# A change to a kernel

A Trainium2 kernel in Tile. Each change is traced through the code before it is run; then its result is given, and at the end why.

## The inputs

From the reference program:

~~~python
D_MODEL = 1024
BATCH = 1
SEQ = 256
DEPTH = 1
N_HEADS = 8
HEAD_DIM = 64
ATTN_WIDTH = N_HEADS * HEAD_DIM
MOBA_BLOCK = 256
MOBA_TOPK = 3
Q_CHUNK = 64
ROPE_THETA = 500000.0
ROT_DIM = HEAD_DIM // 4
CONV_GROUPS = 8
CONV_WIDTH = 512
CONV_K = 3
D_FF = 2816
FFN_CONV_K = 3
GATE_WIDTH = 2 * D_MODEL
IN_WIDTH = 3 * ATTN_WIDTH + 3 * CONV_WIDTH + GATE_WIDTH
DEEPNORM_ALPHA = (2.0 * DEPTH) ** 0.25
DEEPNORM_BETA = (8.0 * DEPTH) ** -0.25
LN_EPS = 1e-5
kernel_name = "hybrid_moba_shortconv_convffn_deepnorm"
_drawn_inputs = setup_inputs
def setup_inputs(seed: int = 0) -> dict:
    key = jax.random.key(seed)
    ks = jax.random.split(key, 16)
    f32 = jnp.float32
    nrm = lambda k, shape, s: jax.random.normal(k, shape, f32) * s
    return {
        "x": jax.random.normal(ks[0], (BATCH, SEQ, D_MODEL), f32),
        "positions": jnp.broadcast_to(jnp.arange(SEQ, dtype=jnp.int32), (BATCH, SEQ)),
        "w_in": nrm(ks[1], (DEPTH, D_MODEL, IN_WIDTH), D_MODEL ** -0.5),
        "b_gate": nrm(ks[2], (DEPTH, GATE_WIDTH), 0.1),
        "w_attn_out": nrm(ks[3], (DEPTH, ATTN_WIDTH, D_MODEL), ATTN_WIDTH ** -0.5),
        "conv_w_mix": nrm(ks[4], (DEPTH, CONV_K, CONV_WIDTH), CONV_K ** -0.5),
        "w_conv_out": nrm(ks[5], (DEPTH, CONV_WIDTH, D_MODEL), CONV_WIDTH ** -0.5),
        "w_o": nrm(ks[6], (DEPTH, D_MODEL, D_MODEL), DEEPNORM_BETA * D_MODEL ** -0.5),
        "ln1_g": 1.0 + nrm(ks[7], (DEPTH, D_MODEL), 0.02),
        "ln1_b": nrm(ks[8], (DEPTH, D_MODEL), 0.02),
        "w_up": nrm(ks[9], (DEPTH, D_MODEL, 2 * D_FF), D_MODEL ** -0.5),
        "conv_w_ffn": nrm(ks[10], (DEPTH, FFN_CONV_K, 2 * D_FF), FFN_CONV_K ** -0.5),
        "w_down": nrm(ks[11], (DEPTH, D_FF, D_MODEL), DEEPNORM_BETA * D_FF ** -0.5),
        "ln2_g": 1.0 + nrm(ks[12], (DEPTH, D_MODEL), 0.02),
        "ln2_b": nrm(ks[13], (DEPTH, D_MODEL), 0.02),
    }
def setup_inputs(seed=0):
    import zlib
    import numpy as np
    out = dict(_drawn_inputs(seed))
    spreads = {}
    factors = {'b_gate': 5.188, 'ln1_g': 2.749, 'ln1_b': 2.867, 'ln2_g': 2.891, 'ln2_b': 2.747}
    for name, (base, spread) in spreads.items():
        noise = np.random.default_rng([zlib.crc32(name.encode()), seed]).standard_normal(out[name].shape)
        drawn = base * np.exp(spread * noise) if base else spread * noise
        out[name] = __import__('jax').numpy.asarray(drawn.astype(out[name].dtype))
    for name, factor in factors.items():
        out[name] = (out[name] * factor).astype(out[name].dtype)
    return out
~~~

## The kernel

This version passes the check below. Parts that the changes do not touch are left out, as marked.

~~~python
import math
from contextlib import ExitStack
import concourse.bass as bass
import concourse.tile as tile
from concourse import mybir
from concourse._compat import with_exitstack
F32 = mybir.dt.float32
F32R = mybir.dt.float32r
BF16 = mybir.dt.bfloat16
I32 = mybir.dt.int32
AF = mybir.ActivationFunctionType
ALU = mybir.AluOpType
P = 128
S = 256
D = 1024
KT = D // P
H = 8
HD = 64
AW = 512
CW = 512
# ... lines 21 to 29 left out
TWO_PI = 6.283185307179586
PI_LO = 3.1415925
MAGIC = 12582912.0
def two_pi_parts(n, bits):
    parts, rest = [], TWO_PI
    for _ in range(n):
        e = math.floor(math.log2(rest))
        q = 2.0 ** (e - bits + 1)
        c = math.floor(rest / q) * q
        parts.append(c)
        rest -= c
# ... lines 41 to 48 stand in the diff
    order = []
    for c in range(1, GROUPS):
        order.append(("u", c))
        if c in DOWN_AFTER:
            order.append(("d", DOWN_AFTER.index(c)))
    done = sum(kind == "d" for kind, _ in order)
    return order + [("d", d) for d in range(done, GROUPS)]
DOWN_AFTER = (3, 5, 7, 9)
FFN_ORDER = ffn_order()
def plan():
    chunks, units, first = [], [], {}
    def chunk(*us):
        c, off = len(chunks), 0
        chunks.append([])
        for k, n, blocks in us:
            chunks[c].append(len(units))
            units.append((c, off, k, n, blocks))
            off += k * n
        assert off <= CHUNK
    def mark(name):
        first[name] = len(units)
    def cols(w, c0):
# ... lines 71 to 85 stand in the diff
        mark(("g", pr))
        cols("w_in", OFF_G + pr * 256)
    for half in range(2):
        for nm in ("ao", "co"):
            mark((nm, half))
            chunk(*[(4, 256, [(nm, 0, 4, half * 512 + u * 256, half * 512 + u * 256 + 256)]) for u in range(2)])
    mark("wo")
    for k in range(0, 8, 2):
        rows("w_o", k)
    for kind, c in [("u", 0)] + FFN_ORDER:
        mark((kind, c))
        if kind == "d":
            rows("w_dn", 2 * c)
            continue
# ... lines 100 to 104 left out
def transfers(chunks, units):
    out, at = [], 0
# ... lines 107 to 116 left out
def layer_kernel(ctx: ExitStack, tc: tile.TileContext, x, wpack, cpack, ln1_g, ln1_b, ln2_g, ln2_b, out):
    nc = tc.nc
    cst = ctx.enter_context(tc.tile_pool(name="cst", bufs=1))
    big = ctx.enter_context(tc.tile_pool(name="big", bufs=1))
    wp = ctx.enter_context(tc.tile_pool(name="wp", bufs=1))
    tmp = ctx.enter_context(tc.tile_pool(name="tmp", bufs=1))
    psum = ctx.enter_context(tc.tile_pool(name="psum", bufs=4, space=bass.MemoryType.PSUM))
    single = ExitStack()
    ps_pool = single.enter_context(tc.tile_pool(name="ps", bufs=4, space=bass.MemoryType.PSUM))
    ctx.enter_context(tc.manual_schedule())
    def acc_bank(name):
        return psum.tile([P, 512], F32, tag="acc", name=name)
# ... lines 129 to 143 stand in the diff
            t = wp.tile([P, CHUNK], F32, tag="raw", name=f"raw{i}", bufs=RAW_BUFS)
# ... lines 145 to 152 stand in the diff
    def split_start(u):
        issue_dma(units[u]["chunk"] + RAW_BUFS - 1)
        alloc(u, "h", "wh")
        alloc(u, "l", "wl")
    def split_h(u):
        issue_dma(units[u]["chunk"] + RAW_BUFS - 1)
        alloc(u, "h", "wh")
        nc.scalar.activation(units[u]["h"], raw_of(u), AF.Copy)
    def split_l(u):
        alloc(u, "l", "wl")
        nc.vector.tensor_tensor(units[u]["l"], raw_of(u), units[u]["h"].bitcast(F32), op=ALU.subtract)
    def raw_of(u):
        un = units[u]
        k, n = un["shape"]
        return raws[un["chunk"]][:, un["off"]:un["off"] + k * n].rearrange("p (k n) -> p k n", k=k)
    def split_part(u, k0, k1, eng=None):
        un = units[u]
        hl_split(un["h"][:, k0:k1], un["l"][:, k0:k1], raw_of(u)[:, k0:k1], eng)
    def split(u, eng=None):
        if u < len(units) and units[u]["h"] is None:
            split_start(u)
            split_part(u, 0, units[u]["shape"][0], eng)
    def hl_split(h, l, src, eng=None):
        nc.scalar.activation(h, src, AF.Copy)
        (eng or nc.vector).tensor_tensor(l, src, h.bitcast(F32), op=ALU.subtract)
# ... lines 178 to 196 left out
    PCOL = [slice(0, 128), slice(128, 384)]
    neghalf = cst.tile([P, 1], F32, name="neghalf")
    nc.gpsimd.memset(neghalf, -0.5)
    neghalf2 = cst.tile([P, 1], F32, name="neghalf2")
    invf = cst.tile([P, 8], F32, name="invf")
    for i, f in enumerate(INV_FREQ):
        nc.gpsimd.memset(invf[:, i:i + 1], f)
    consts = cst.tile([P, 162], F32, name="consts")
    nc.sync.dma_start(consts, cpack)
    posi = consts[:, 160:162].bitcast(I32)
    xT = big.tile([P, KT, 2, S], F32R, tag="xT", name="xT")
    xh, xl = xT[:, :, 0], xT[:, :, 1]
    def w_ffn(tap, j):
        return consts[:, tap * 44 + j:tap * 44 + j + 1]
    def bias_gate(j):
        return consts[:, 132 + j:133 + j]
# ... lines 213 to 237 stand in the diff
        nc.tensor.matmul(o, al, bh, start=False, stop=stop)
    def unit_rows(u, k0, banks, ah, al, first, last, ts=(0, 1)):
        un = units[u]
        nk = un["shape"][0]
        for t in ts:
            for k in range(nk):
                mm3(banks[t], ah[:, k0 + k, t * P:(t + 1) * P], al[:, k0 + k, t * P:(t + 1) * P],
                    un["h"][:, k, :], un["l"][:, k, :], first and k == 0, last and k == nk - 1)
    def unit_cols(u, o, bh, bl, n0=0):
        un = units[u]
        nk = un["shape"][0]
        for k in range(nk):
            wh, wl = un["h"][:, k, n0:n0 + P], un["l"][:, k, n0:n0 + P]
            nc.tensor.matmul(o, wh, bh[:, k, :], start=k == 0, stop=False)
            nc.tensor.matmul(o, wh, bl[:, k, :], start=False, stop=False)
            nc.tensor.matmul(o, wl, bh[:, k, :], start=False, stop=k == nk - 1)
    def unit_cols_wide(u, bank, b):
        un = units[u]
        nk = un["h"].shape[1]
        for k in range(nk):
            nc.tensor.matmul(bank, un["h"][:, k, :], b[:, k].rearrange("p a s -> p (a s)"), start=k == 0, stop=False)
        for k in range(nk):
            nc.tensor.matmul(bank[:, 0:S], un["l"][:, k, :], b[:, k, 0], start=False, stop=k == nk - 1)
    LA = 4
    cur = {"u": 0}
    def ahead(u):
        for v in range(cur["u"], u + LA + 1):
            split(v)
        cur["u"] = max(cur["u"], u + LA + 1)
# ... lines 267 to 275 stand in the diff
        nc.vector.transpose(out.rearrange("p q g i -> p g q i"), rows.rearrange("p (g q j) -> p g q j", g=4, j=32))
    qk = big.tile([P, 2, 2, AW], F32, tag="rows", name="qk")
    qks = big.tile([P, 2, QUADS, 2, 4, 32], F32, tag="x", name="qks")
    qkT = big.tile([P, 2, KT, S], F32R, tag="b16", name="qkT")
    vpt = big.tile([P, 3584], F32R, tag="c16", name="vpt")
    vp = vpt[:, 0:2048].rearrange("p (t g e d) -> p t g e d", t=2, g=4, e=4)
    PT = vpt[:, 2048:3584].rearrange("p (a j n) -> p a j n", a=2, j=2)
    aT = big.tile([P, 2, 4, S], F32R, tag="d8", name="aT")
    yT = big.tile([P, 2, 4, S], F32R, tag="e8", name="yT")
    TN = {}
    def rope(t):
        xv = qk[:, t].rearrange("p a (h d) -> p (a h) d", d=HD)[:, :, 0:16].rearrange("p h (i f) -> p h i f", i=2)
        a = scratch([P, 16, 2, 8], f"ra{t}")
        b = scratch([P, 16, 2, 8], f"rb{t}")
        co = cs[:, 0, t][:, None, None, :].to_broadcast([P, 16, 2, 8])
        si = cs[:, 1, t][:, None, None, :].to_broadcast([P, 16, 2, 8])
        nc.vector.tensor_tensor(a, xv, co, op=ALU.mult)
        nc.vector.tensor_tensor(b, xv, si, op=ALU.mult)
        nc.vector.tensor_tensor(xv[:, :, 0, :], a[:, :, 0, :], b[:, :, 1, :], op=ALU.subtract)
        nc.vector.tensor_tensor(xv[:, :, 1, :], a[:, :, 1, :], b[:, :, 0, :], op=ALU.add)
    def qk_turn(t):
# ... lines 297 to 312 stand in the diff
        return qkT[:, a, 2 * n:2 * n + 2, :].rearrange("p f (b i) -> p f b i", i=32)
    def qk_high(n):
        nc.scalar.activation(qk_part(0, n), qkl(n), AF.Copy)
    def qk_low(n):
        nc.vector.tensor_tensor(qk_part(1, n), qkl(n), qk_part(0, n).bitcast(F32), op=ALU.subtract)
    SB, SM, PR = {}, {}, {}
    def scores(ps):
        for p in ps:
            SB[p] = [ps_bank(f"s{p}_{j}") for j in range(2)]
        for p in ps:
            for t in range(2):
                n = (t + 1) * P
                for a, b in ((0, 0), (0, 1), (1, 0)):
                    for j in range(2):
                        hs = slice(j * HD, (j + 1) * HD)
                        nc.tensor.matmul(SB[p][j][:, t * 256:t * 256 + n], qkT[hs, a, p, t * P:(t + 1) * P],
                                         qkT[hs, b, 4 + p, 0:n], start=a + b == 0, stop=a == 1)
    def masked(p):
        st = tmp.tile([P, 16], F32, tag="st", name=f"st{p}", bufs=4)
        sm = scratch([P, 2, 384], f"sm{p}", tag="pr", bufs=PR_BUFS)
        for t in range(2):
            for j in range(2):
                nc.vector.tensor_tensor_reduce(
                    out=sm[:, j, PCOL[t]], in0=SB[p][j][:, t * 256:t * 256 + P * (t + 1)], in1=MASK[t], scale=SCALE,
                    scalar=-3.0e38, op0=ALU.add, op1=ALU.max, accum_out=st[:, 2 * t + j:2 * t + j + 1])
        nc.vector.tensor_scalar(st[:, 4:8], st[:, 0:4], -1.0, None, op0=ALU.mult)
        SM[p] = (sm, st)
    def exps(p):
        sm, st = SM[p]
        for t in range(2):
            for j in range(2):
                i = 2 * t + j
                nc.scalar.activation(sm[:, j, PCOL[t]], sm[:, j, PCOL[t]], AF.Exp, bias=st[:, 4 + i:5 + i],
                                     accum_out=st[:, 8 + i:9 + i])
        PR[p] = (sm, st)
    def normalize(p):
        pr, st = PR[p]
        nc.vector.reciprocal(st[:, 12:16], st[:, 8:12])
# ... lines 351 to 360 stand in the diff
    def probs_write(p):
        d = turned.tile([P, QUADS, 192], F32, tag="pt", name=f"pd{p}")
# ... lines 363 to 369 stand in the diff
                              d.rearrange("(b j) q r -> j b q r", b=QUADS)[:, :, q])
        TN["pl", p] = land.rearrange("p b m i -> p m b i")
    def probs_part(a):
        return PT[:, a].rearrange("p j (m b i) -> p (j m) b i", m=3, i=32)
    def probs_high(p):
        nc.scalar.activation(probs_part(0), TN["pl", p], AF.Copy)
    def probs_low(p):
        nc.vector.tensor_tensor(probs_part(1), TN.pop(("pl", p)), probs_part(0).bitcast(F32), op=ALU.subtract)
    def attend(p):
        PR[p, "o"] = [ps_bank(f"av{p}_{j}") for j in range(2)]
        for j in range(2):
            b = PR[p, "o"][j]
            v = [vp[:, t, p, 2 * j:2 * j + 2].rearrange("p e d -> p (e d)") for t in range(2)]
            nc.tensor.matmul(b.rearrange("p (a q) -> p a q", a=2), v[0], PT[:, :, j, 0:256], start=True, stop=False)
            nc.tensor.matmul(b.rearrange("p (a q) -> p a q", a=2)[:, :, 128:256], v[1], PT[:, :, j, 256:384],
                             start=False, stop=True)
    def attend_act(p):
        PR[p, "c"] = scratch([P, 2, S], f"ac{p}")
        for j in range(2):
            hs, ls = slice(j * HD, (j + 1) * HD), slice((1 - j) * HD, (2 - j) * HD)
            nc.scalar.activation(PR[p, "c"][hs, 0], PR[p, "o"][j][hs, S:2 * S], AF.Copy)
            nc.scalar.activation(PR[p, "c"][hs, 1], PR[p, "o"][j][ls, 0:S], AF.Copy)
    def attend_dve(p):
        c = PR[p, "c"]
# ... lines 394 to 447 stand in the diff
                                 start=k == 0 and p == 0, stop=k == KT - 1 and p == 2)
    split_start(1)
    issue_dma(RAW_BUFS - 1)
    nc.vector.tensor_copy(xh[:, 0, :], raws[0][:, 0:S])
# ... lines 452 to 479 stand in the diff
        CB["h"] = [scratch([P, CW], f"ch{t}") for t in range(2)]
        for t in range(2):
            nc.scalar.activation(CB["h"][t], GB["h"][t], AF.Copy)
    def conv_z(t):
        if t == 0:
            CB["s"] = big.tile([P, 2, 2, QUADS, 4, 32], F32, tag="x", name="convs")
        z = CB["h"][t]
        nc.vector.tensor_tensor(z, GB["c"][t], z, op=ALU.mult)
        turn512(CB["s"][:, 0, t], z)
    def conv_b(t):
        turn512(CB["s"][:, 1, t], GB["b"][t])
    def conv_write(n):
        d = turned.tile([2, P, 512], F32, tag="cv", name=f"cvd{n}")
        CB["d", n] = d
        nc.sync.dma_start(d.rearrange("t p n -> p t n"), CB["s"][:, n].rearrange("p t q g i -> p t (q g i)"))
    def conv_read(n):
        if n == 0:
            CB["l"] = big.tile([P, 2, 2 * QUADS, 4, 32], F32, tag="rows", name="convl")
        dv = CB.pop(("d", n)).rearrange("t (b j) (q r) -> j (t b) q r", b=QUADS, q=QUADS)
        for q in range(QUADS):
            nc.sync.dma_start(CB["l"][32 * q:32 * q + 32, n].rearrange("j b g i -> j b (g i)"), dv[:, :, q])
# ... lines 501 to 511 stand in the diff
    def mix_low(h):
        part = [yT[:, a, 2 * h:2 * h + 2].rearrange("p g (b i) -> p g b i", i=32) for a in range(2)]
        nc.vector.tensor_tensor(part[1], CB["l"][:, 0].rearrange("p b g i -> p g b i")[:, 2 * h:2 * h + 2],
                                part[0].bitcast(F32), op=ALU.subtract)
    GB = {}
    gates = None
    def gate(j):
        nc.scalar.activation(gates[:, j % 8, j // 8, :], GB.pop(("s", j)), AF.Sigmoid, bias=bias_gate(j))
    def gate_act(j):
        GB["s", j] = scratch([P, S], f"gs{j}")
# ... lines 522 to 597 stand in the diff
        GB[j] = acc_bank(f"g{j}")
# ... lines 599 to 612 stand in the diff
        nc.gpsimd.dma_start(ln1[:, i, :], bass.AP(tensor=g.tensor, offset=g.offset, ap=[[0, P], [1, D]]))
    mT = big.tile([P, 2, KT, S], F32R, tag="c16", name="mT")
    M = {}
    def mix(i, bank):
        t = scratch([P, 2, S], f"m{i}")
        nc.vector.tensor_tensor(t, gates[:, i], bank.rearrange("p (a t) -> p a t", a=2), op=ALU.mult)
        nc.vector.tensor_tensor(t[:, 0], t[:, 0], t[:, 1], op=ALU.add)
        M[i] = t[:, 0]
    def mix_hl(i):
        hl_split(mT[:, 0, i, :], mT[:, 1, i, :], M.pop(i))
    for half in range(2):
        for e in range(2):
            ua, uc = U[("ao", half)] + e, U[("co", half)] + e
# ... lines 626 to 645 left out
    def norm_first(r, mv, ln, cs):
        nc.vector.scalar_tensor_tensor(r[:, cs], r[:, cs], mv[:, 0:1], ln[:, 0, cs], op0=ALU.subtract, op1=ALU.mult)
    x1 = big.tile([P, 2, D], F32, tag="rows", name="x1")
    x1T = big.tile([P, KT, 2, S], F32R, tag="xT", name="x1T")
    def residual(t, nh, bank, res, r, stats, piece, c0, c1):
        nc.vector.scalar_tensor_tensor(r[:, c0:c1], res[:, t, c0:c1], ALPHA, bank[:, c0 - nh * 512:c1 - nh * 512],
                                       op0=ALU.mult, op1=ALU.add)
        nc.vector.bn_stats(stats[:, piece, :], r[:, c0:c1])
    def norm1(t, r, stats):
        mv = norm_stats(r, stats, 2)
        for c in range(2):
            cc = slice(c * 512, (c + 1) * 512)
            norm_apply(x1[:, t, cc], r[:, cc], mv, ln1[:, 0, cc], ln1[:, 1, cc])
    def wo_rows(k, t, banks, nhs=(0, 1)):
        un = units[U["wo"] + k]
# ... lines 661 to 666 stand in the diff
    for k in range(8):
        for v in range(cur["u"], min(U["wo"] + k + LA + 1, U["u", 0] + 1)):
            split(v)
            cur["u"] = v + 1
        wo_rows(k, 0, banks)
        if k < 2:
            mix_hl(6 + k)
    for nh in range(2):
        residual(0, nh, banks[nh], xr, r1[0], st1[0], nh, nh * 512, nh * 512 + 512)
    norm1(0, r1[0], st1[0])
    nc.scalar.activation(neghalf2, neghalf, AF.Silu)
    banks = [acc_bank(f"o1{nh}") for nh in range(2)]
# ... lines 679 to 684 left out
    def x1_transpose(t, cs=(0, 1)):
# ... lines 686 to 700 left out
    stg = big.tile([P, 2, 2, QUADS, 4, 32], F32, tag="d8", name="stg")
    uts = big.tile([P, 2, 2 * QUADS, 4, 32], F32, tag="x", name="uts")
    UT, FF, DR, reads = {}, {}, {}, {}
    def exchange(c):
        d = turned.tile([2, P, 512], F32, tag="u", name=f"ud{c}")
        UT[c] = uts[:, c % 2]
        DR[c] = d
        TURN.dma_start(d.rearrange("t p n -> p t n"), stg[:, c % 2].rearrange("p t q g i -> p t (q g i)"))
    def collect(c):
        dv = DR.pop(c).rearrange("t (b j) (q r) -> j (t b) q r", b=QUADS, q=QUADS)
        for q in range(QUADS):
            TURN.dma_start(UT[c][32 * q:32 * q + 32].rearrange("j b g i -> j b (g i)"), dv[:, :, q])
    def unit_of(i, a):
        return UT[i // 2][:, :, 2 * a + i % 2, :]
    def conv_act(i, a):
        j = a * NP + i
# ... lines 717 to 723 stand in the diff
                                       op0=ALU.mult, op1=ALU.add)
        nc.vector.scalar_tensor_tensor(rows_of(FF["c", i][:, a]), unit_of(i, a), w_ffn(2, j), rows_of(sec[:, 0:S]),
                                       op0=ALU.mult, op1=ALU.add)
    def glu_act(i):
        FF["s", i] = scratch([P, S], f"fs{i}")
        nc.scalar.activation(FF["s", i], FF["c", i][:, 0], AF.Silu)
    def glu_dve(i):
        FF["f", i] = scratch([P, S], f"ff{i}")
        nc.gpsimd.tensor_tensor(FF["f", i], FF.pop(("s", i)), FF.pop(("c", i))[:, 1], op=ALU.mult)
    def high_act(i):
        nc.scalar.activation(f_tile(i)[:, 0, :], FF["f", i], AF.Copy)
# ... lines 735 to 740 stand in the diff
            for a in range(2):
                pending.append((at, i, 1.0, lambda i=i, a=a: conv_act(i, a), lambda i=i, a=a: conv_dve(i, a)))
            pending.append((at, i, 0.45, lambda i=i: glu_act(i), lambda i=i: glu_dve(i)))
            pending.append((at, i, 0.45, lambda i=i: high_act(i), lambda i=i: low_dve(i)))
    residual(1, 0, banks[0], xr, r1[1], st1[1], 0, 0, 512)
    x1_transpose(0)
    for k in range(4, 8):
        wo_rows(k, 1, banks, (1,))
    residual(1, 1, banks[1], xr, r1[1], st1[1], 1, 512, 1024)
    norm1(1, r1[1], st1[1])
    cur["u"] = U["u", 0] + 4
    u0 = U["u", 0]
# ... lines 753 to 775 left out
    def down(i, ts=(0, 1), nhs=(0, 1)):
        un = units[U["d", i // 2] + i % 2]
# ... lines 778 to 783 left out
    def down_part(i, bank, c):
        un = units[U["d", i // 2] + i % 2]
# ... lines 786 to 795 left out
    def slot(k, budget=1.5):
        if k in reads:
            collect(reads.pop(k))
        items = take(k, budget)
        for item in items:
# ... lines 801 to 808 left out
        for item in items:
# ... lines 810 to 863 left out
def packed(inputs):
# ... lines 865 to 868 left out
    chunks, units, _ = plan()
    rows = np.zeros((len(chunks), P, CHUNK), np.float32)
    for c, off, k, n, blocks in units:
# ... lines 872 to 895 left out
~~~

## The check

Each version is built for the chip and then run in the instruction-level simulator with its race detector on. The run must end, and the outputs must be finite and agree with the reference within bounds. A version can fail by a data race, a semaphore race, a deadlock, NaN or inf, wrong values, a read of memory that it has not written, or a refusal by the build. The simulator fills memory that was never written with NaN and refuses most reads of bytes that still belong to an earlier tile. Tile gives a tile its slot at its first write; tiles of one tag take their slots in the order in which the code first writes them, while other ready work may be reordered; a deadlock over slots is found when the kernel is built. The race detector takes semaphore waits and drains, with what follows from them, as order. Queue order serves between TensorE's matmuls and transposes, except in the row-tile case below; on another engine it does not order a compute instruction's write after an earlier compute instruction's read, whatever the distance. It also counts as data races, when nothing orders them, two engines on one PSUM bank and 32-partition quadrant, reads included; two matmuls from different row tiles of one tiling mode into one bank and quadrant; and two Pool instructions in which different Q7 cores both read or both write the same 16 partitions, the cores being counted from each operand's start partition. A wait on an engine's compute instruction covers its earlier compute instructions. Most reads of SBUF or PSUM bytes last written under another tensor's name are refused, padding included.

## Change 1, to the kernel above

~~~diff
--- before.py
+++ after.py
@@ -41,8 +41,8 @@
     parts.append(rest)
     return parts
 CHUNK = 2048
-PIECES = {0: (0, 256, 768, 1280, 1792), 1: (0, 768, 1792)}
-OFF_B, OFF_C, OFF_H, OFF_G = 3 * AW, 3 * AW + CW, 3 * AW + 2 * CW, 3 * AW + 3 * CW
+PIECES = {0: (0, 256, 768, 1280), 1: (0, 768, 1280)}
+OFF_V, OFF_B, OFF_C, OFF_H, OFF_G = 2 * AW, 3 * AW, 3 * AW + CW, 3 * AW + 2 * CW, 3 * AW + 3 * CW
 TAIL = 8
 GROUPS = NP // 2
 def ffn_order():
@@ -71,15 +71,13 @@
         chunk(*[(8, P, [(w, 0, 8, c0 + u * P, c0 + (u + 1) * P)]) for u in range(2)])
     def rows(w, k):
         chunk(*[(1, D, [(w, k + u, k + u + 1, 0, D)]) for u in range(2)])
-    mark("qkv")
+    mark("qk")
     for k in range(KT):
-        chunk((1, S, [("xT", k, k + 1, 0, S)]),
-              (2, 512, [("w_in", k, k + 1, 0, 1024)]),
-              (1, 512, [("w_in", k, k + 1, 1024, 1536)]))
+        chunk((1, S, [("xT", k, k + 1, 0, S)]), (2, 512, [("w_in", k, k + 1, 0, 1024)]))
     def wide(w, c0):
         for half in range(2):
             chunk(*[(2, 512, [(w, k, k + 2, c0, c0 + 512)]) for k in (4 * half, 4 * half + 2)])
-    for off in (OFF_H, OFF_C, OFF_B):
+    for off in (OFF_V, OFF_H, OFF_C, OFF_B):
         mark(off)
         wide("w_in", off)
     for pr in range(8):
@@ -129,15 +127,13 @@
     def ps_bank(name):
         return ps_pool.tile([P, 512], F32, tag="ps", name=name)
     def scratch(shape, name, bufs=None, tag="scr"):
-        return tmp.tile(shape, F32, tag=tag, name=name, bufs=bufs or 7)
-    xr = big.tile([P, 2, D], F32, tag="x", name="xr")
-    RAW_BUFS, HL_BUFS, PR_BUFS = 3, 9, 5
+        return tmp.tile(shape, F32, tag=tag, name=name, bufs=bufs or 6)
+    RAW_BUFS, HL_BUFS, PR_BUFS = 3, 9, 4
     TURN = nc.sync
     chunks, plan_units, U = plan()
     blocks = transfers(chunks, plan_units)
     units = [dict(chunk=c, off=off, shape=(k, n), h=None, l=None) for c, off, k, n, _ in plan_units]
     raws = []
-    XR_CHUNK = 20
     def issue_dma(c):
         while len(raws) <= c and len(raws) < len(chunks):
             i = len(raws)
@@ -145,8 +141,6 @@
             raws.append(t)
             for a, b, off in blocks[i]:
                 nc.sync.dma_start(t[:, a:b], wpack[off:off + P * (b - a)].rearrange("(p n) -> p n", p=P))
-            if i == XR_CHUNK:
-                nc.sync.dma_start(xr, x[0].rearrange("(t p) d -> p t d", p=P))
     def alloc(u, part, tag):
         k, n = units[u]["shape"]
         units[u][part] = wp.tile([P, k, n], F32R, tag=tag, name=f"{tag}{u}", bufs=HL_BUFS)
@@ -213,25 +207,33 @@
     def w_mix(tap, j):
         return consts[:, 148 + tap * 4 + j:149 + tap * 4 + j]
     cs = cst.tile([P, 2, 2, 8], F32, name="cs")
-    def rope_tables():
-        posf = cst.tile([P, 2], F32, name="posf")
-        nc.vector.tensor_copy(posf, posi)
-        ang = cst.tile([P, 2, 8], F32, name="ang")
-        nc.vector.tensor_tensor(ang, posf[:, :, None].to_broadcast([P, 2, 8]),
-                                invf[:, None, :].to_broadcast([P, 2, 8]), op=ALU.mult)
-        n = cst.tile([P, 2, 2, 8], F32, name="nrev")
-        r = cst.tile([P, 2, 2, 8], F32, name="rrem")
-        for f, ph in ((0, 0.25), (1, 0.0)):
-            nc.vector.tensor_scalar(n[:, f], ang, 1.0 / TWO_PI, ph, op0=ALU.mult, op1=ALU.add)
-        nc.vector.tensor_scalar(n, n, MAGIC, MAGIC, op0=ALU.add, op1=ALU.subtract)
+    RT = {}
+    def rope_tables(step):
+        if step == 0:
+            posf = cst.tile([P, 2], F32, name="posf")
+            nc.vector.tensor_copy(posf, posi)
+            RT["a"] = cst.tile([P, 2, 8], F32, name="ang")
+            nc.vector.tensor_tensor(RT["a"], posf[:, :, None].to_broadcast([P, 2, 8]),
+                                    invf[:, None, :].to_broadcast([P, 2, 8]), op=ALU.mult)
+            RT["n"] = cst.tile([P, 2, 2, 8], F32, name="nrev")
+            RT["r"] = cst.tile([P, 2, 2, 8], F32, name="rrem")
+        ang, n, r = RT["a"], RT["n"], RT["r"]
         parts = two_pi_parts(6, 4)
-        for f in range(2):
-            nc.vector.scalar_tensor_tensor(r[:, f], n[:, f], -parts[0], ang, op0=ALU.mult, op1=ALU.add)
-        for c in parts[1:]:
-            nc.vector.scalar_tensor_tensor(r, n, -c, r, op0=ALU.mult, op1=ALU.add)
-        nc.vector.tensor_scalar(r[:, 0], r[:, 0], math.pi / 2, None, op0=ALU.add)
-        nc.vector.tensor_scalar(r, r, PI_LO, -PI_LO, op0=ALU.min, op1=ALU.max)
-        nc.scalar.activation(cs, r, AF.Sin)
+        if step == 0:
+            for f, ph in ((0, 0.25), (1, 0.0)):
+                nc.vector.tensor_scalar(n[:, f], ang, 1.0 / TWO_PI, ph, op0=ALU.mult, op1=ALU.add)
+            nc.vector.tensor_scalar(n, n, MAGIC, MAGIC, op0=ALU.add, op1=ALU.subtract)
+        elif step == 1:
+            for f in range(2):
+                nc.vector.scalar_tensor_tensor(r[:, f], n[:, f], -parts[0], ang, op0=ALU.mult, op1=ALU.add)
+            for c in parts[1:3]:
+                nc.vector.scalar_tensor_tensor(r, n, -c, r, op0=ALU.mult, op1=ALU.add)
+        else:
+            for c in parts[3:]:
+                nc.vector.scalar_tensor_tensor(r, n, -c, r, op0=ALU.mult, op1=ALU.add)
+            nc.vector.tensor_scalar(r[:, 0], r[:, 0], math.pi / 2, None, op0=ALU.add)
+            nc.vector.tensor_scalar(r, r, PI_LO, -PI_LO, op0=ALU.min, op1=ALU.max)
+            nc.scalar.activation(cs, r, AF.Sin)
     def mm3(o, ah, al, bh, bl, start, stop):
         nc.tensor.matmul(o, ah, bh, start=start, stop=False)
         nc.tensor.matmul(o, ah, bl, start=False, stop=False)
@@ -267,9 +269,10 @@
     QUADS = P // 32
     turned = ctx.enter_context(tc.tile_pool(name="turned", bufs=2, space=bass.MemoryType.DRAM))
     taps = [cst.tile([P, 2, S + 1], F32, name=f"tap{r}") for r in range(2)]
-    second = tmp.tile([P, 2, S + 1], F32, tag="z", name="second", bufs=1)
-    for tap in taps + [second]:
+    second = tmp.tile([P, S + 1], F32, tag="z", name="second", bufs=1)
+    for tap in taps:
         nc.gpsimd.memset(tap[:, :, 0:1], 0.0)
+    nc.gpsimd.memset(second[:, 0:1], 0.0)
     def rows_of(x):
         return x.rearrange("p (b i) -> p b i", i=32)
     def turn512(out, rows):
@@ -297,16 +300,14 @@
         for a in range(2):
             turn512(qks[:, t, :, a], qk[:, t, a])
     def qk_write(t):
-        d = turned.tile([P, QUADS, 256], F32, tag="qk", name=f"qkd{t}")
-        TN["qk", t] = d
-        nc.sync.dma_start(d, qks[:, t].rearrange("p q a g i -> p q (a g i)"))
-    def qk_read(t):
         if t == 0:
-            TN["qkl"] = big.tile([P, 2, QUADS, KT, 32], F32, tag="rows", name="qkl")
-        land, d = TN["qkl"], TN.pop(("qk", t))
+            TN["qkd"] = turned.tile([2, P, QUADS, 256], F32, tag="qk", name="qkd", bufs=1)
+        nc.sync.dma_start(TN["qkd"][t], qks[:, t].rearrange("p q a g i -> p q (a g i)"))
+    def qk_read():
+        land = TN["qkl"] = big.tile([P, 2, QUADS, KT, 32], F32, tag="rows", name="qkl")
         for q in range(QUADS):
-            nc.sync.dma_start(land[32 * q:32 * q + 32, t].rearrange("j b f i -> j b (f i)"),
-                              d.rearrange("(b j) q r -> j b q r", b=QUADS)[:, :, q])
+            nc.sync.dma_start(land[32 * q:32 * q + 32].rearrange("j t b f i -> j (t b) (f i)"),
+                              TN["qkd"].rearrange("t (b j) q r -> j (t b) q r", b=QUADS)[:, :, q])
     def qkl(n):
         return TN["qkl"].rearrange("p t b f i -> p f (t b) i")[:, 2 * n:2 * n + 2]
     def qk_part(a, n):
@@ -351,10 +352,10 @@
         for t in range(2):
             for j in range(2):
                 i = 2 * t + j
-                nc.vector.tensor_scalar(pr[:, j, PCOL[t]], pr[:, j, PCOL[t]], st[:, 12 + i:13 + i], None, op0=ALU.mult)
+                nc.gpsimd.tensor_scalar(pr[:, j, PCOL[t]], pr[:, j, PCOL[t]], st[:, 12 + i:13 + i], None, op0=ALU.mult)
     def probs_turn(p):
-        pr = PR.pop(p)[0]
-        stg = scratch([P, QUADS, 6, 32], f"ps{p}", tag="pr", bufs=PR_BUFS)
+        pr = PR[p][0]
+        stg = scratch([P, QUADS, 6, 32], f"ps{p}", tag="ps", bufs=2)
         nc.vector.transpose(stg.rearrange("p q m i -> p m q i"),
                             pr.rearrange("p j n -> p (j n)").rearrange("p (m q i) -> p m q i", q=QUADS, i=32))
         TN["ps", p] = stg
@@ -363,7 +364,7 @@
         TN["pd", p] = d
         nc.sync.dma_start(d, TN.pop(("ps", p)).rearrange("p q m i -> p q (m i)"))
     def probs_read(p):
-        land = scratch([P, QUADS, 6, 32], f"pl{p}", tag="pr", bufs=PR_BUFS)
+        land = PR.pop(p)[0].rearrange("p j n -> p (j n)").rearrange("p (b m i) -> p b m i", b=QUADS, i=32)
         d = TN.pop(("pd", p))
         for q in range(QUADS):
             nc.sync.dma_start(land[32 * q:32 * q + 32].rearrange("j b m i -> j b (m i)"),
@@ -394,54 +395,66 @@
         for j in range(2):
             hs = slice(j * HD, (j + 1) * HD)
             nc.vector.tensor_tensor(c[hs, 0], PR[p, "o"][j][hs, 0:S], c[hs, 0], op=ALU.add)
-        nc.vector.tensor_tensor(c[:, 0], c[:, 0], c[:, 1], op=ALU.add)
+        nc.gpsimd.tensor_tensor(c[:, 0], c[:, 0], c[:, 1], op=ALU.add)
     def attend_high(p):
         nc.scalar.activation(aT[:, 0, p, :], PR[p, "c"][:, 0], AF.Copy)
     def attend_low(p):
         nc.vector.tensor_tensor(aT[:, 1, p, :], PR.pop((p, "c"))[:, 0], aT[:, 0, p, :].bitcast(F32), op=ALU.subtract)
-    after, pending = {}, []
-    QK_LATE = 6
-    def at(k, f, *a):
-        after.setdefault(k, []).append((f, a))
-    def item(k, who, cost, act, dve, *a, then=None):
-        pending.append((k, who, cost, (lambda: act(*a)) if act else None, (lambda: dve(*a)) if dve else None, then))
-    def take(k, budget):
-        out, used = [], set()
-        for it in list(pending):
-            if budget > 0 and it[0] <= k and it[1] not in used:
-                used.add(it[1])
-                out.append(it)
-                pending.remove(it)
-                budget -= it[2]
-        return out
+    tasks, ended, pending = [], {}, []
+    QK_LATE = 3
+    def task(name, needs, act=None, dve=None, cost=0.0, pe=None):
+        tasks.append((name, needs, act, dve, cost, pe))
+    def step(k, budget, ahead):
+        now, more = [], True
+        while more:
+            more = False
+            for t in list(tasks):
+                name, needs, act, dve, cost, pe = t
+                if any(n not in ended or ended[n] + lag > k for n, lag in needs):
+                    continue
+                if not pe and cost and (budget <= 0 or cost > budget + 0.3):
+                    continue
+                tasks.remove(t)
+                ended[name] = k
+                budget -= cost
+                more = True
+                if pe:
+                    pe()
+                else:
+                    now.append(t)
+                break
+        for t in now:
+            if t[2]:
+                t[2]()
+        ahead(k)
+        for t in now:
+            if t[3]:
+                t[3]()
     def evac_rows(i, banks):
         for t in range(2):
             nc.scalar.activation(qk[:, t, i, :], banks[t], AF.Copy)
-    def evac_v(banks):
-        for t in range(2):
-            src = banks[t].rearrange("p (g e d) -> p g e d", g=4, e=2)
-            nc.scalar.activation(vp[:, t, :, 0:4:3], src, AF.Copy)
-            nc.vector.tensor_tensor(vp[:, t, :, 1:3], src, vp[:, t, :, 0:4:3].bitcast(F32), op=ALU.subtract)
-    C0 = U[OFF_H]
+    def v_high(t):
+        nc.scalar.activation(vp[:, t, :, 0:4:3], GB["v"][t].rearrange("p (g e d) -> p g e d", g=4, e=2), AF.Copy)
+    def v_low(t):
+        nc.vector.tensor_tensor(vp[:, t, :, 1:3], GB["v"][t].rearrange("p (g e d) -> p g e d", g=4, e=2),
+                                vp[:, t, :, 0:4:3].bitcast(F32), op=ALU.subtract)
+    C0 = U[OFF_V]
     def x_split(k):
         issue_dma(k + RAW_BUFS - 1)
         hl_split(xh[:, k, :], xl[:, k, :], raws[k][:, 0:S])
-    def qkv_split(k):
+    def qk_split(k):
         if k < KT:
             x_split(k)
-            u = U["qkv"] + 3 * k + 1
+            u = U["qk"] + 2 * k + 1
             if k < 3:
                 split_start(u)
                 split_part(u, 0, 1)
                 split_part(u, 1, 2)
             split(u)
-            split(u + 1)
-    def qkv_weights(k, m):
-        ua, ub = (units[U["qkv"] + 3 * k + 1 + e] for e in range(2))
-        return (ub["h"][:, 0, :], ub["l"][:, 0, :]) if m == 2 else (ua["h"][:, m, :], ua["l"][:, m, :])
-    banks = [[acc_bank(f"{m}{t}") for t in range(2)] for m in "qk"] + [[ps_bank(f"v{t}") for t in range(2)]]
-    def qkv_passes(k, m, ts, ps):
-        wh, wl = qkv_weights(k, m)
+    banks = [[acc_bank(f"{m}{t}") for t in range(2)] for m in "qk"]
+    def qk_passes(k, m, ts, ps):
+        un = units[U["qk"] + 2 * k + 1]
+        wh, wl = un["h"][:, m, :], un["l"][:, m, :]
         for t in ts:
             for p in ps:
                 nc.tensor.matmul(banks[m][t], (xl if p == 2 else xh)[:, k, t * P:(t + 1) * P], wl if p == 1 else wh,
@@ -452,28 +465,23 @@
     nc.vector.tensor_tensor(xl[:, 0, :], raws[0][:, 0:S], xh[:, 0, :].bitcast(F32), op=ALU.subtract)
     w0, wh0, wl0 = raw_of(1), units[1]["h"], units[1]["l"]
     nc.vector.tensor_copy(wh0[:, 0], w0[:, 0])
-    qkv_passes(0, 0, (0, 1), (0, 2))
+    qk_passes(0, 0, (0, 1), (0, 2))
     nc.vector.tensor_tensor(wl0[:, 0], w0[:, 0], wh0[:, 0].bitcast(F32), op=ALU.subtract)
-    qkv_passes(0, 0, (0, 1), (1,))
+    qk_passes(0, 0, (0, 1), (1,))
     split_part(1, 1, 2)
-    qkv_passes(0, 1, (0, 1), (0, 2, 1))
-    split(2)
-    qkv_passes(0, 2, (0, 1), (0, 2, 1))
-    qkv_split(1)
-    qkv_split(2)
+    qk_passes(0, 1, (0, 1), (0, 2, 1))
+    qk_split(1)
+    qk_split(2)
     for k in range(1, KT):
-        for m in range(3):
-            if k >= KT - 2 and m < 2:
+        for m in range(2):
+            if k >= KT - 2:
                 split(C0 + 2 * (k - KT + 2) + m)
-            qkv_passes(k, m, (0, 1), (0, 1, 2))
+            qk_passes(k, m, (0, 1), (0, 1, 2))
             if k == KT - 1:
-                if m < 2:
-                    evac_rows(m, banks[m])
-                else:
-                    evac_v(banks[m])
-        qkv_split(k + 2)
-        if k == 2:
-            rope_tables()
+                evac_rows(m, banks[m])
+        qk_split(k + 2)
+        if 2 <= k < 5:
+            rope_tables(k - 2)
     cur["u"] = C0 + 4
     CB = {}
     def conv_h_act():
@@ -501,11 +509,11 @@
     def mix_act(g):
         nc.scalar.activation(rows_of(taps[g % 2][:, 0, 1:S + 1]), CB["l"][:, 0, :, g], AF.Copy, scale=w_mix(0, g))
     def mix_dve(g):
-        z, sec = CB["l"][:, 0, :, g], second[:, g % 2]
+        z, sec = CB["l"][:, 0, :, g], second
         nc.vector.scalar_tensor_tensor(rows_of(sec[:, 1:S + 1]), z, w_mix(1, g), rows_of(taps[g % 2][:, 0, 0:S]),
                                        op0=ALU.mult, op1=ALU.add)
         nc.vector.scalar_tensor_tensor(z, z, w_mix(2, g), rows_of(sec[:, 0:S]), op0=ALU.mult, op1=ALU.add)
-        nc.vector.tensor_tensor(z, z, CB["l"][:, 1, :, g], op=ALU.mult)
+        nc.gpsimd.tensor_tensor(z, z, CB["l"][:, 1, :, g], op=ALU.mult)
     def mix_high(h):
         nc.scalar.activation(yT[:, 0, 2 * h:2 * h + 2].rearrange("p g (b i) -> p g b i", i=32),
                              CB["l"][:, 0].rearrange("p b g i -> p g b i")[:, 2 * h:2 * h + 2], AF.Copy)
@@ -522,76 +530,68 @@
         nc.scalar.activation(GB["s", j], GB[j][:, S:2 * S], AF.Copy)
     def gate_dve(j):
         nc.vector.tensor_tensor(GB["s", j], GB.pop(j)[:, 0:S], GB["s", j], op=ALU.add)
-    def qk_turned(k):
-        at(k + 1, qk_write, 0)
-        at(k + 1, qk_write, 1)
-        at(k + 3, qk_read, 0)
-        at(k + 3, qk_read, 1)
-        for n in (0, 2, 1, 3):
-            item(k + QK_LATE + n % 2, ("qk", n), 0.75, qk_high, qk_low, n, then=(qk_ready, n))
-    def qk_ready(k, n):
-        if n >= 2:
-            h = n - 2
-            at(k + 2 if h == 0 else max(k + 2, TN["s0"] + 3), scores, (2 * h, 2 * h + 1))
-            k = k + 2 if h == 0 else max(k + 2, TN["s0"] + 3)
-            TN["s0"] = k
-            for p in (2 * h, 2 * h + 1):
-                item(k + 1, ("p", p), 1.6, None, masked, p)
-                item(k + 2, ("p", p), 0.3, exps, None, p)
-                item(k + 3, ("p", p), 1.0, None, normalize, p)
-                item(k + 3, ("p", p), 0.9, None, probs_turn, p, then=(probs_turned, p))
-    def probs_turned(k, p):
-        at(k + 1, probs_write, p)
-        at(k + 3, probs_read, p)
-        item(max(k + 5, TN.get("att", 0) + 2), ("p", p), 0.9, probs_high, probs_low, p, then=(probs_ready, p))
-    def probs_ready(k, p):
-        TN["att"] = k + 1
-        at(k + 1, attend, p)
-        item(k + 2, ("p", p), 1.3, attend_act, attend_dve, p)
-        item(k + 2, ("p", p), 0.4, attend_high, attend_low, p)
-    def conv_z_turned(k):
-        at(k + 1, conv_write, 0)
-        at(k + 3, conv_read, 0)
-    def conv_b_turned(k):
-        at(k + 1, conv_write, 1)
-        at(k + 3, conv_read, 1)
-        for g in range(4):
-            item(k + 5, "y", 1.2, mix_act, mix_dve, g)
-        for h in range(2):
-            item(k + 5, "y", 0.7, mix_high, mix_low, h)
+    def rope_turn(t):
+        rope(t)
+        qk_turn(t)
+        qk_write(t)
+    def load_x():
+        TN["x"] = big.tile([P, 2, D], F32, tag="x", name="xr")
+        nc.sync.dma_start(TN["x"], x[0].rearrange("(t p) d -> p t d", p=P))
+    for j in range(16):
+        task(("gs", j), [(("g", j), 1)] + ([(("gs", j - 1), 0)] if j else []), lambda j=j: gate_act(j), lambda j=j: gate_dve(j), 0.35)
+        task(("gg", j), [(("gs", j), 1)] + ([(("gg", j - 1), 0)] if j else [("s1", 0)]), lambda j=j: gate(j))
     for t in range(2):
-        item(0, "rope", 0.8, None, rope, t)
-        item(0, "rope", 0.8, None, qk_turn, t, then=(qk_turned,) if t else None)
-    item(4, "h", 0.1, conv_h_act, None)
+        task(("v", t), [("gv", 1)], lambda t=t: v_high(t), lambda t=t: v_low(t), 0.7)
+        task(("rope", t), [("start", t)], None, lambda t=t: rope_turn(t), 1.8)
+    task("qkr", [(("rope", 1), 2)], pe=qk_read)
+    for n in (0, 2, 1, 3):
+        task(("qk", n), [("qkr", QK_LATE)], lambda n=n: qk_high(n), lambda n=n: qk_low(n), 0.75)
+    task("s0", [(("qk", 0), 2), (("qk", 2), 2), (("v", 0), 1), (("v", 1), 1)], pe=lambda: scores((0, 1)))
+    task("s1", [(("qk", 1), 2), (("qk", 3), 2), (("m", 0), 1), (("m", 1), 1)], pe=lambda: scores((2, 3)))
+    for p in range(4):
+        task(("m", p), [(f"s{p // 2}", 1)], None, lambda p=p: masked(p), 1.5)
+        task(("e", p), [(("m", p), 1)], lambda p=p: exps(p), None, 0.2)
+        task(("n", p), [(("e", p), 1)], None, lambda p=p: normalize(p), 0.2)
+        task(("pt", p), [(("n", p), 2)], None, lambda p=p: probs_turn(p), 0.9)
+        task(("pw", p), [(("pt", p), 1)], pe=lambda p=p: probs_write(p))
+        task(("pr", p), [(("pw", p), 2)], pe=lambda p=p: probs_read(p))
+        task(("ph", p), [(("pr", p), 2)] + ([(("at", p - 1), 0)] if p else []), lambda p=p: probs_high(p), lambda p=p: probs_low(p), 0.9)
+        task(("at", p), [(("ph", p), 1), (("m", p % 2 + 2), 1)] + ([(("ad", p - 2), 1)] if p > 1 else []), pe=lambda p=p: attend(p))
+        task(("ad", p), [(("at", p), 1)], lambda p=p: attend_act(p), lambda p=p: attend_dve(p), 0.9)
+        task(("ah", p), [(("ad", p), 1)], lambda p=p: attend_high(p), lambda p=p: attend_low(p), 0.4)
+    task("ch", [("gh", 1)], conv_h_act, None, 0.1)
     for t in range(2):
-        item(8, "z", 1.4, None, conv_z, t, then=(conv_z_turned,) if t else None)
+        task(("z", t), [("gc", 1), ("ch", 1)], None, lambda t=t: conv_z(t), 1.3)
+    task("zw", [(("z", 1), 1)], pe=lambda: conv_write(0))
+    task("zr", [("zw", 2), (("qk", 0), 0), (("qk", 1), 0), (("qk", 2), 0), (("qk", 3), 0)], pe=lambda: conv_read(0))
     for t in range(2):
-        item(12, "b", 0.7, None, conv_b, t, then=(conv_b_turned,) if t else None)
+        task(("b", t), [("gb", 1), (("z", 1), 0)], None, lambda t=t: conv_b(t), 0.7)
+    task("bw", [(("b", 1), 1)], pe=lambda: conv_write(1))
+    task("br", [("bw", 2), ("zr", 0)], pe=lambda: conv_read(1))
+    task("x", [("br", 1)], pe=load_x)
+    for g in range(4):
+        task(("y", g), [("br", 2)], lambda g=g: mix_act(g), lambda g=g: mix_dve(g), 0.9)
+    for h in range(2):
+        task(("yh", h), [(("y", 2 * h), 1), (("y", 2 * h + 1), 1)], lambda h=h: mix_high(h), lambda h=h: mix_low(h), 0.7)
     done = {"h": cur["u"] - C0, "l": cur["u"] - C0}
-    def mid_slot(k, budget=1.6):
-        for f, a in after.pop(k, []):
-            f(*a)
-        items = take(k, budget)
-        for it in items:
-            if it[3]:
-                it[3]()
+    def mid_ahead(k):
         while done["h"] < min(k + LA + 2, MID):
             split_h(C0 + done["h"])
             done["h"] += 1
         while done["l"] < min(k + LA + 1, MID):
             split_l(C0 + done["l"])
             done["l"] += 1
-        for it in items:
-            if it[4]:
-                it[4]()
-            if it[5]:
-                it[5][0](k, *it[5][1:])
+    def mid_slot(k, budget=1.5):
+        step(k, budget, mid_ahead)
+    ended["start"] = 0
     MID = U[("ao", 0)] + 4 - C0
-    for nm, off in (("h", OFF_H), ("c", OFF_C), ("b", OFF_B)):
-        GB[nm] = [acc_bank(f"{nm}{t}") for t in range(2)]
+    for nm, off in (("v", OFF_V), ("h", OFF_H), ("c", OFF_C), ("b", OFF_B)):
+        GB[nm] = [(ps_bank if nm == "v" else acc_bank)(f"{nm}{t}") for t in range(2)]
         for c in range(4):
             u = U[off] + c
             unit_rows(u, 2 * c, GB[nm], xh, xl, c == 0, c == 3)
+            if c == 3:
+                ended["g" + nm] = u - C0
             mid_slot(u - C0)
     for j in range(16):
         u = U[("g", 0)] + j
@@ -599,14 +599,13 @@
         unit_cols_wide(u, GB[j], xT)
         if j == 0:
             gates = big.tile([P, 8, 2, S], F32, tag="b16", name="gates")
-        pending.insert(0, (u - C0 + 1, "gs", 0.35, lambda j=j: gate_act(j), lambda j=j: gate_dve(j), None))
-        pending.insert(1, (u - C0 + 2, "g", 0.0, lambda j=j: gate(j), None, None))
+        ended["g", j] = u - C0
         mid_slot(u - C0)
     k = U[("ao", 0)] - C0
-    while pending or after:
+    while tasks:
         mid_slot(k)
         k += 1
-    assert not after, after
+        assert k < 60, [t[0] for t in tasks]
     cur["u"] = C0 + MID
     ln1 = big.tile([P, 2, D], F32, tag="d8", name="ln1")
     for i, g in enumerate((ln1_g, ln1_b)):
@@ -661,6 +660,7 @@
         for nh in nhs:
             mm3(banks[nh], mT[:, 0, k, t * P:(t + 1) * P], mT[:, 1, k, t * P:(t + 1) * P],
                 un["h"][:, 0, nh * 512:(nh + 1) * 512], un["l"][:, 0, nh * 512:(nh + 1) * 512], k == 0, k == 7)
+    xr = TN["x"]
     r1 = [xr[:, t] for t in range(2)]
     st1 = [tmp.tile([P, 4, 6], F32, tag="stats", name=f"stats{t}", bufs=2) for t in range(2)]
     banks = [acc_bank(f"o0{nh}") for nh in range(2)]
@@ -717,7 +717,7 @@
         nc.scalar.activation(rows_of(taps[i % 2][:, a, 1:S + 1]), unit_of(i, a), AF.Copy, scale=w_ffn(0, j))
     def conv_dve(i, a):
         j = a * NP + i
-        first, sec = taps[i % 2][:, a], second[:, a]
+        first, sec = taps[i % 2][:, a], second
         if a == 0:
             FF["c", i] = scratch([P, 2, S], f"fc{i}", tag="pr", bufs=PR_BUFS)
         nc.vector.scalar_tensor_tensor(rows_of(sec[:, 1:S + 1]), unit_of(i, a), w_ffn(1, j), rows_of(first[:, 0:S]),
@@ -735,6 +735,15 @@
     def low_dve(i):
         ft = f_tile(i)
         nc.vector.tensor_tensor(ft[:, 1, :], FF.pop(("f", i)), ft[:, 0, :].bitcast(F32), op=ALU.subtract)
+    def take(k, budget):
+        out, used = [], set()
+        for item in list(pending):
+            if budget > 0 and item[0] <= k and item[1] not in used:
+                used.add(item[1])
+                out.append(item)
+                pending.remove(item)
+                budget -= item[2]
+        return out
     def release(c, at):
         for e in range(2):
             i = 2 * c + e
~~~

### Trace

1. Hunks in order.
   - `PIECES`/`OFF_V`: chunks of the first phase shrink from 1792 to 1280 columns.
   - `plan`: the v weights leave the qk chunks and become a `wide` section.
   - `scratch`: 7 to 6 slots; `PR_BUFS` 5 to 4; `xr` is no longer allocated at the top.
   - `issue_dma`: its x load is removed.
   - `rope_tables`: three steps.
   - `second`: [P, S+1], tag `z`.
   - `qk_write`/`qk_read`: one DRAM tile, one read of four DMAs.
   - `normalize`: on Pool. `probs_turn`: tag `ps`, 2 slots. `probs_read`: lands in the old `pr` tile.
   - `attend_dve`: last add on Pool.
   - `after`/`item`/`take` become `task`/`step`; v is evacuated by tasks.
   - qk loops: two m per k.
   - `mix_dve`: one `second`, a multiply on Pool.
   - Middle schedule: a task graph.
   - `xr = TN["x"]`; `conv_dve` uses `second`; `take` moves down.

2. Plan. A first-phase chunk is 256 + 2·512 = 1280, matching the last entry of `PIECES`. Two units per chunk give `U["qk"] + 2 * k + 1`, that is 1, 3, ..., 15. `wide` makes four (2, 512) units, and `unit_rows(u, 2 * c, ...)` covers k 0..7. The body of `transfers` is left out. The indices printed agree.

3. `rope_tables` runs with step 0, 1, 2 at k = 2, 3, 4. parts[0], parts[1:3] and parts[3:] cover all six parts, and `RT` keeps the tiles. Its last write, `cs`, precedes `rope(0)`. Closed.

4. Is the new `qk_read` access well formed? In `t (b j) q r`, t steps 128 rows and b steps 32 rows with count 4, so (t b) merges. `land` t, b, f, i are contiguous with partitions in dim 0. `qk_write(0)` and `qk_write(1)` fill both halves before the read. Closed.

5. `probs_read` view: 4·6·32 = 768 = 2·384 elements, same tile name. `probs_turn` reads it on Vector first, and the DMA needs `pd`, itself written from that transpose. `gpsimd` operands in `normalize`, `attend_dve` and `mix_dve` are all SBUF, as the Trainium skill's rule that Pool cannot touch PSUM requires. Closed.

6. `second` now serves both `a`. Column 0 is set by the memset; columns 1..S are rewritten each time by Vector ahead of the read `sec[:, 0:S]`. Closed.

7. Tag `x` runs `qks`, `convs`, `xr`, `uts`; `load_x` comes a step after `conv_read(1)`, after `conv_write(1)` has read `convs`. Tag `rows` runs `qk`, `qkl`, `convl`, `x1`. A `pe` task runs at once while `now` work is emitted later, so lag 0 in `zr` could place the write before the last reads of `qkl`. Whether the steps coincide depends on the run of the scheduler, done next.

8. The slots. v is k 0..3, h 4..7, c 8..11, b 12..15, gates 16..31. Budget is 1.5, and a task with a cost fits when budget > 0 and cost ≤ budget + 0.3. List order is gs/gg, v/rope, qkr, qk, s0, s1, the four p groups, then ch, z, and the rest.
   - k=0: rope 0 (1.8 fits). k=1: rope 1. k=3: qkr (1 + 2). k=4: v0, v1.
   - k=6 (3 + QK_LATE): qk0, qk2, budget 0. k=7: qk1, qk3.
   - k=8: s0, and ch since gh = 7.
   - k=9: m0, budget 0. k=10: e0 leaves 1.3, m1 (1.5 ≤ 1.6) leaves -0.2.
   - k=11: s1 (m1 at 10), n0, e1. z needs gc + 1 = 12.
   - k=12: n1 leaves 1.3, m2 leaves -0.2. z0 gets nothing.
   - k=13: pt0 leaves 0.6, e2 leaves 0.4. z0 costs 1.3 > 0.7, refused.
   - k=14: pw0; pt1 leaves 0.6, n2 leaves 0.4. z0 refused.
   - k=15: pw1; m3 leaves 0. z0 refused.
   - k=16: pr0; pt2 leaves 0.6, e3 leaves 0.4. z0 refused.
   - k=17: gs0 (g0 = 16) leaves 1.15; pr1, pw2; n3 leaves 0.95; z0 is 1.3 > 1.25, refused.
   
   The question of step 7 closes here: qk ended at 7, while `zr` waits on `zw`, which waits on z1, so they never share a step.

9. Continue to find z0. k=18: gs1, gg0, ph0. k=19: gs2, gg1, at0, ph1. k=20: gs3, ad0. k=21: gs4, ah0, ad1. k=22: gs5, ah1, ph2. k=23: gs6, pt3. k=24: gs7, ad2. k=25: gs8, ah2 leaves 0.75, and z0 is refused. k=26: gs9 leaves 1.15 and z0 runs. z1 follows at 27, b0 and b1 at 29. So `conv_z(0)` is written in the code nine slots after `gate_dve(0)`.

10. Who holds the accumulator banks then? `psum` has `bufs=4`, one tag `acc`. The q and k banks are freed by `evac_rows`. h0, h1, c0, c1 take four. b0, b1 at k=12 take the two that `conv_h_act` freed at k=8. `GB[j] = acc_bank(f"g{j}")` for j=0 is first written by `unit_cols_wide` at k=16. At that point:
   - c0, c1 are read only by `nc.vector.tensor_tensor(z, GB["c"][t], z, op=ALU.mult)` in `conv_z`, at k=26, 27.
   - b0, b1 are read only by `turn512(CB["s"][:, 1, t], GB["b"][t])`, at k=29.
   
   All four slots are held, with no reader emitted yet. The v banks are in `ps_pool` and give no relief.

11. Does this close into a cycle? g0's matmul waits for c0's release, hence for `conv_z(0)` on Vector. Ahead of it in Vector's code order stands `gate_dve(0)`, `GB.pop(j)[:, 0:S]`, which reads g0. The kernel uses `tc.manual_schedule()`, so the emitted engine order is meant to stand. Then g0 waits for conv_z(0), conv_z(0) waits for gate_dve(0), and gate_dve(0) waits for g0.

12. Could reordering of ready work break it? `conv_z(0)` depends on ready c0 and `ch0`, and `convs` waits only for `qks` to be freed. A scheduler free to lift it past `gate_dve(0)` would escape. The manual schedule speaks against that, though its treatment of order is not printed.

13. `ps` pool for comparison: s0 takes four banks after v0 and v1; s1 takes four after m0, m1; `at` p waits for m2 or m3, and for p > 1 also for `ad` p-2. Those needs are written out. The gate loop, which sets `ended["g", j]`, has no such guard towards z or b. The final loop's bound, `assert k < 60`, is not at risk: br is at 32, x at 33, the y tasks soon after.

14. Weighing. Layouts, operand placement and the tags `x`, `rows` and `pr` hold. The fault met first is the slot cycle over `acc`: four banks held by c and b when g0 wants one, their readers queued behind g0's own reader. It depends on fixed costs and is the same on every run. A build-time report of a deadlock is expected.

Verdict before the run: it deadlocks (chance of passing: 8 in 100).

### Result

The version deadlocked.

~~~text
DeadlockException: Deadlock detected!
Tile g0_819 (needed by I-820, InstMatmult from kernel.py::260) is waiting for a slot of tag 'acc' of pool 'psum' (bufs=4); all of that tag's slots are held by b0_713, b1_714, c0_556, c1_557.
Tile raw22_946 (needed by I-947, InstDMACopy from kernel.py::143) is waiting for a slot of tag 'raw' of pool 'wp' (bufs=3); all of that tag's slots are held by raw19_759, raw20_806, raw21_876.
If the tiles on a line above must be live at the same time, raise bufs= for their tag or give some of them another tag.
  line 901, in kernel: with tile.TileContext(nc) as tc:
~~~

## Trying a fix

Steps 9 to 11 found this fault: g0_819 asks for an `acc` slot at I-820 while c0_556, c1_557, b0_713, b1_714 hold all four, `conv_z` being queued behind `gate_dve(0)`. `conv_z` must be taken by slot 16; list position decides that. The raw22_946 line likely follows from it.

~~~diff
--- before.py
+++ after.py
@@ -551,4 +551,7 @@
     for p in range(4):
         task(("m", p), [(f"s{p // 2}", 1)], None, lambda p=p: masked(p), 1.5)
+    for t in range(2):
+        task(("z", t), [("gc", 1), ("ch", 1)], None, lambda t=t: conv_z(t), 1.3)
+    for p in range(4):
         task(("e", p), [(("m", p), 1)], lambda p=p: exps(p), None, 0.2)
         task(("n", p), [(("e", p), 1)], None, lambda p=p: normalize(p), 0.2)
@@ -561,6 +564,4 @@
         task(("ah", p), [(("ad", p), 1)], lambda p=p: attend_high(p), lambda p=p: attend_low(p), 0.4)
     task("ch", [("gh", 1)], conv_h_act, None, 0.1)
-    for t in range(2):
-        task(("z", t), [("gc", 1), ("ch", 1)], None, lambda t=t: conv_z(t), 1.3)
     task("zw", [(("z", 1), 1)], pe=lambda: conv_write(0))
     task("zr", [("zw", 2), (("qk", 0), 0), (("qk", 1), 0), (("qk", 2), 0), (("qk", 3), 0)], pe=lambda: conv_read(0))
~~~

Masks now run at 9, 10, 12, 13, then z0 at 14 and z1 at 15, before g0 at 16. Each later gate reader frees a bank, so b0 and b1 may stay until 18. The turns fall at 16, 17, 19, 20; probability reads 0 and 1, at 19 and 20, precede writes 2 and 3, at 20 and 21. All tasks end by 33. A race or space fault behind the deadlock remains the main risk. Chance of passing: 80 in 100.

The patched version passed the check.

The run confirms that the patch cures the slot deadlock in the simulated check; the patched version was not run on a chip. The slot numbers in the forecast are hand counts, printed by no run. "`conv_z` must be taken by slot 16" holds for `conv_z(0)` alone: g0's own reader can then free a bank for g1. Some attention work moves later, `pt` 0 from 13 to 16.

## Why change 1 failed

The slot rule decides: Tile reuses a slot only after its tile's last reader, so that reader must not be queued behind work that needs the new tile. The section on the check says that a tile gets its slot at its first write, and the build's report names the tiles that hold the slots. In the kernel before the change, `pending` listed the `z` and `b` items ahead of the attention items that were appended as they became ready, and `take` accepted any cost while budget remained.

On a chip. The build stops while the instructions are being ordered, so no program exists and nothing reaches a chip.

The trace in hindsight. The forecast was right. Steps 8 to 11 decided it, and recounting every slot from 0 to 29 gives the trace's values, including the narrow refusal at k=17. Step 12's doubt, that ready work might be lifted past `gate_dve(0)`, is settled: the build reported the deadlock. That step and step 11 rested on an unprinted treatment of order under `tc.manual_schedule()`. Step 3 miscounts: `two_pi_parts(6, 4)` returns seven parts, six from its loop and the one that `parts.append(rest)` adds; the three slices cover all seven, so its conclusion stands. Step 2 left the body of `transfers` open; the patched version passes with it unchanged. The raw tag, the message's second line, was not followed in the trace; the patched version leaves that tag's lines alone and passes, which fits a consequence of the first fault.

To carry over. When a fixed-slot schedule becomes a budgeted task list, run the list by hand and check that, for every tile whose slot must be reused, none of its readers waits, through an engine's queue or through data, for work that needs the tile that takes the slot.
